# A change to a kernel

A Trainium2 kernel in raw Bass. Each change is traced through the code before it is run; then its result is given, and at the end why.

## The inputs

From the reference program:

~~~python
D_MODEL = 2048
BATCH = 1
SEQ = 256
DEPTH = 1
GRID_W = 64
CTX_LEN = 256
EPS = 1e-6
A_WIDTH = D_MODEL // 2
A_HEAD = 64
A_HEADS = A_WIDTH // A_HEAD
A_DECAY_RANK = 64
A_ICLR_RANK = 64
A_LN_EPS = 64e-5
B_WIDTH = D_MODEL // 2
B_HEADS = 4
B_KEY = B_WIDTH // 2
B_DK = B_KEY // B_HEADS
B_DV = B_WIDTH // B_HEADS
B_GATE_RANK = 16
B_GATE_NORM = 16.0
B_CHUNK = 64
IN_SIZES = (3 * A_WIDTH, A_WIDTH, 2 * A_DECAY_RANK, 2 * A_ICLR_RANK,
            B_KEY, B_KEY, B_WIDTH, B_WIDTH, 2 * B_GATE_RANK, D_MODEL, D_MODEL)
P_IN = 3 * A_WIDTH + A_WIDTH + 2 * A_DECAY_RANK + 2 * A_ICLR_RANK + 2 * B_KEY + 2 * B_WIDTH + 2 * B_GATE_RANK + 2 * D_MODEL
_first_inputs = first_inputs
_narrow_inputs = first_inputs
DEPTH_2 = 2
HEAD_DIM = 128
ROPE_THETA = 10000.0
NORM_EPS = 1e-6
A_HEADS_2 = 8
A_WIDTH_2 = A_HEADS_2 * HEAD_DIM
DIL_CONFIGS = ((128, 1), (512, 4), (2048, 16))
B_VDIM = 2 * HEAD_DIM
B_WIDTH_2 = B_HEADS * B_VDIM
Q_BLOCK = 128
C_HEADS = D_MODEL // HEAD_DIM
def setup_inputs(seed=0):
    out = dict(first_inputs(seed))
    for name, value in second_inputs(seed + 1).items():
        if name != "x":
            out[name + "_2"] = value
    return out
def setup_inputs(seed=0):
    import zlib
    import numpy as np
    out = dict(_drawn_inputs(seed))
    spreads = {}
    factors = {'norm_ab_2': 4.393, 'subln_ab_2': 8.0, 'norm_c_2': 8.0, 'final_norm_2': 2.84}
    for name, (base, spread) in spreads.items():
        noise = np.random.default_rng([zlib.crc32(name.encode()), seed]).standard_normal(out[name].shape)
        drawn = base * np.exp(spread * noise) if base else spread * noise
        out[name] = __import__('jax').numpy.asarray(drawn.astype(out[name].dtype))
    for name, factor in factors.items():
        out[name] = (out[name] * factor).astype(out[name].dtype)
    return out
~~~

## The kernel

This version passes the check below. Parts that the changes do not touch are left out, as marked.

~~~python
import itertools
import math
from contextlib import ExitStack
import concourse.bass as bass
from concourse import mybir
F32 = mybir.dt.float32
F32R = mybir.dt.float32r
ALU = mybir.AluOpType
ACT = mybir.ActivationFunctionType
AX = mybir.AxisListType
P = 128
T = 256
KT = 16
UK = 8
RING = 4
LEAD = 3
DEEP = 8
C = 64
EPS = 1e-6
LN_EPS = 64e-5
PAIRS = 8
GH = 4
DECAY = math.exp(-0.5)
WORK = 20000
KEYS_AT, SUMS_AT = 6144, 14848
U_MOD = 64
U_LORA, U_PAIR, U_GLA, U_MERGE, U_OUT, U_HEAD, U_DIFF = 4, 8, 12, 6, 2, 8, 16
S_LORA = 0
S_PAIR = S_LORA + U_LORA
S_GLA = S_PAIR + U_PAIR * PAIRS
S_MERGE = S_GLA + U_GLA * GH
S_OUT1 = S_MERGE + U_MERGE * KT
S_DIL = S_OUT1 + U_OUT * KT
S_DIFF = S_DIL + U_HEAD * 8
S_OUT2 = S_DIFF + U_DIFF * 4
S_CAUS = S_OUT2 + U_OUT * KT
# ... lines 37 to 43 stand in the diff
_n = 0
for _name, _w in (("norm_g", KT), ("b_mod", 48), ("final_g", KT), ("norm_ab", KT), ("norm_c", KT),
                  ("final_norm", KT), ("b_norm_g", 2), ("subln", 2), ("gk_b", 8), ("lam", 4), ("cond", 32)):
    PV[_name] = slice(_n, _n + _w)
    _n += _w
NPV = _n
PP = {"k": 0, "v": 9, "r": 18, "w0": 27, "a0": 29, "k_k": 31, "k_a": 32, "r_k": 33, "ln_g": 34, "ln_b": 35}
PP_W2, PP_A2, NPP = 36, 36 + P, 36 + 2 * P
CN = {}
_n = 0
for _name, _w in (("ident", P), ("mean", P), ("head", P), ("keep", 512), ("strict", 2 * C), ("incl", 2 * C),
                  ("one", 4 * C), ("merge", 4 * C), ("last", 2 * C), ("eye", C), ("gmask", 2 * P)):
    CN[_name] = slice(_n, _n + _w)
    _n += _w
NCN = _n
CN2 = {"cos": slice(0, 512), "sin": slice(512, 1024), "dil": slice(1024, 1024 + 384), "caus": slice(1408, 1408 + 384)}
NCN2 = 1408 + 384
def build(nc, stream, narrow, xT, par, pair_par, gk_w, consts, consts2, outT):
    ctx = ExitStack()
    with ctx:
        def sb(name, cols, dt=F32, parts=P):
            return ctx.enter_context(nc.sbuf_tensor(name, [parts, cols], dt))
        def sem(name):
            return ctx.enter_context(nc.semaphore(name))
        raw = [sb(f"raw{r}", UK * P).ap().rearrange("p (k n) -> p k n", k=UK) for r in range(RING)]
        whi = [sb(f"whi{r}", UK * P, F32R).ap().rearrange("p (k n) -> p k n", k=UK) for r in range(RING)]
        wlo = [sb(f"wlo{r}", UK * P, F32R).ap().rearrange("p (k n) -> p k n", k=UK) for r in range(RING)]
# ... lines 71 to 92 left out
                    handle, base = free.pop(0)
                else:
                    handle, base = sem(f"{phase}_{name}"), 1
                    fresh.append(handle)
                if "=" in name:
                    name, per = name.split("=")
                    out[name] = Count(handle, base, int(per), 1)
                else:
                    out[name] = Count(handle, base, int(per or 1), trips)
            return out
        def open_counts(sp):
            for handle in fresh:
                sp.sem_inc(handle, 1)
        def retire(old):
            free.extend((c.sem, c.end) for c in old.values())
        raw_in = [sem(f"raw_in{r}") for r in range(RING)]
        mod_used = sem("mod_used")
        hi_done = sem("hi_done")
        lo_done = sem("lo_done")
        unit_used = sem("unit_used")
# ... lines 113 to 119 stand in the diff
                eng.wait_ge(unit_used, s - (RING - 1))
        def split_hi(act, slot, s):
            if isinstance(s, int):
                rounds = s // RING + 1
            else:
                i, per, k = s
                rounds = i * (per // RING) + k // RING + 1
# ... lines 127 to 133 stand in the diff
                s = i * per + k
            pool.wait_ge(hi_done, s + 1)
            wait_used(pool, s)
            nc.gpsimd.tensor_tensor(wlo[slot], raw[slot], whi[slot].bitcast(F32), ALU.subtract).then_inc(lo_done, 1)
        def mm_unit(pe, slot, s, out, sel, k0, first, last):
            pe.wait_ge(lo_done, s + 1)
            ins = None
            for k in range(UK):
                mh, ml = ahi[:, sel, k0 + k, :], alo[:, sel, k0 + k, :]
                nc.tensor.matmul(out, whi[slot][:, k, :], mh, start=first and k == 0, stop=False)
                nc.tensor.matmul(out, whi[slot][:, k, :], ml, start=False, stop=False)
                ins = nc.tensor.matmul(out, wlo[slot][:, k, :], mh, start=False, stop=last and k == UK - 1)
            return ins.then_inc(unit_used, 1)
        def mm_tile(pe, base, i, per, k, out, sel):
            mm_unit(pe, (base + k) % RING, i * per + (base + k), out, sel, 0, True, False)
            return mm_unit(pe, (base + k + 1) % RING, i * per + (base + k + 1), out, sel, UK, False, True)
        def parts_copy(act, held, bank):
            return nc.scalar.activation(held, ps[:, bank, T:], ACT.Copy)
        def parts_sum(dve, held, bank):
            return nc.vector.tensor_tensor(ps[:, bank, 0:T], ps[:, bank, 0:T], held, ALU.add)
        def mm_wide(pe, slot, s, bank, hl, k0, first, last, tile_ready=None):
            pe.wait_ge(lo_done, s + 1)
            both_parts = ps[:, bank, :].rearrange("p (b t) -> p b t", b=2)
            ins = None
            for k in range(UK):
                if tile_ready is not None:
                    tile_ready(k0 + k)
                nc.tensor.matmul(both_parts, whi[slot][:, k, :], hl[:, :, k0 + k, :], start=first and k == 0, stop=False)
                ins = nc.tensor.matmul(ps[:, bank, 0:T], wlo[slot][:, k, :], hl[:, 0, k0 + k, :], start=False,
                                       stop=last and k == UK - 1)
            return ins.then_inc(unit_used, 1)
        def mm_wide_tile(pe, base, i, per, k, bank, hl):
            mm_wide(pe, (base + k) % RING, i * per + (base + k), bank, hl, 0, True, False)
            return mm_wide(pe, (base + k + 1) % RING, i * per + (base + k + 1), bank, hl, UK, False, True)
        both = slice(0, 2)
        work_stack = ctx.enter_context(ExitStack())
        NW = UK * NARROW
        with nc.sbuf_tensor("narrows", [P, 4, NW + P - NARROW], F32R) as narrows:
            nhi, nlo = narrows[:, 0:2], narrows[:, 2:4]
            narrow_pads = narrows[:, :, NW:]
        LWA = work_stack.enter_context(nc.sbuf_tensor("LWA", [P, 2, 512], F32))
        LG = work_stack.enter_context(nc.sbuf_tensor("LG", [32, 512], F32))
        headr = work_stack.enter_context(nc.sbuf_tensor("headr", [P, P], F32R)).ap()
        with nc.sbuf_tensor("before_keys", [P, KEYS_AT], F32), nc.sbuf_tensor("key_sums", [P, 2, 512], F32R) as key_sums:
# ... lines 178 to 183 stand in the diff
        wide = W[:, 8704:9216].rearrange("p (k c) -> p k c", c=32)
        rstd = W[:, 9216:9728]
        sq = W[:, 9728:9728 + 2048].rearrange("p (b s t) -> p b s t", b=4, s=2)
        part = W[:, 9728:9728 + 512]
        nraw = (W[:, 8448:8448 + NW], W[:, 10240:10240 + NW])
        nraw_in = [sem(f"nraw_in{n}") for n in range(2)]
        nhi_done = sem("nhi_done")
        nlo_done = sem("nlo_done")
        narrow_used = sem("narrow_used")
        s_par = sem("s_par")
        s_x = [sem(f"s_x{n}") for n in range(4)]
        s_silu = sem("s_silu")
        s_cond = sem("s_cond")
        s_cns = sem("s_cns")
        s_masks = sem("s_masks")
        s_sqa = sem("s_sqa")
        s_sqd = sem("s_sqd")
        s_sqmm = sem("s_sqmm")
        s_ms = sem("s_ms")
        s_part = sem("s_part")
# ... lines 204 to 221 left out
        LORA_LOAD = {3: (0, 1), 20: (2,), 26: (3,), 36: (S_PAIR,), 50: (S_PAIR + 1,)}
# ... lines 223 to 227 left out
                sp.wait_ge(mod_used, m - DEEP + 1)
            sp.dma_start(mraw[m % DEEP], stream[m]).then_inc(mraw_in[m % DEEP], 16)
        def sp_lora_units(sp, m):
            for s in LORA_LOAD.get(m, ()):
                if s >= RING:
                    sp.wait_ge(lo_done, s - RING + 1)
                load_unit(sp, s % RING, U_BASE + s)
            if m in NARROW_LOAD:
                n = NARROW_LOAD[m]
                if n:
                    sp.wait_ge(s_comb, 1)
                sp.dma_start(nraw[n], narrow[n]).then_inc(nraw_in[n], 16)
        def sp_start(sp):
            for n in range(4):
                k = slice(n * KT // 4, (n + 1) * KT // 4)
                sp.dma_start(xin[:, :, k, :], xT[:, :, k, :]).then_inc(s_x[n], 16)
            for m in range(DEEP):
                sp_mod_unit(sp, m)
                sp_lora_units(sp, m)
        def sp_mod(sp):
# ... lines 248 to 253 stand in the diff
            with sp.Fori(0, n // RING) as i:
                for r in range(RING):
                    sp.wait_ge(lo_done, i * RING + (base + r - RING + 1))
                    load_unit(sp, (base + r) % RING, i * RING + (U_BASE + base + r))
        def act_cond(act):
            act.dma_start(pv[:, :], par).then_inc(s_par, 16)
            act.dma_start(cns[:, 0:2 * P], consts[:, 0:2 * P]).then_inc(s_cns, 16)
            act.wait_ge(s_par, 16)
            nc.scalar.activation(small[:, 32:64], pv[:, PV["cond"]], ACT.Tanh, scale=0.5).then_inc(s_silu, 1)
        def dve_cond(dve):
            nc.vector.memset(kst_e, EPS).then_inc(s_ms, 1)
            nc.vector.memset(wide, 0.0).then_inc(s_ms, 1)
            dve.wait_ge(s_silu, 1)
            nc.vector.scalar_tensor_tensor(small[:, 32:64], small[:, 32:64], 1.0, pv[:, PV["cond"]], ALU.add, ALU.mult)\
                .then_inc(s_cond, 1)
            dve.wait_ge(s_cond, 1)
            dve.wait_ge(s_ms, 2)
            nc.vector.tensor_scalar(wide[:, :, 0:2], small[:, 32:64].rearrange("p (k c) -> p k c", c=2), 0.5, None, ALU.mult)\
                .then_inc(s_cond, 1)
# ... lines 273 to 320 left out
        def act_row(act, q):
# ... lines 322 to 324 left out
            nc.scalar.activation(row[:, q % 2, :], ps[:, 1 - q % 2, 0:P], ACT.Copy).then_inc(s_row, 1)
# ... lines 326 to 347 left out
        def dve_hl(dve, k):
            for s in range(2):
                dve.wait_ge(s_xn, 2 * k + s + 1)
                dve.wait_ge(s_hhi, 2 * k + s + 1)
                nc.vector.scalar_tensor_tensor(alo[:, s, k, :], xin[:, s, k, :], mod_v[:, k, s:s + 1],
                                               ahi[:, s, k, :].bitcast(F32), ALU.add, ALU.subtract).then_inc(s_hlo, 1)
        def act_narrow(act, n):
            act.wait_ge(nraw_in[n], 16)
            nc.scalar.activation(nhi[:, n, 0:NW], nraw[n], ACT.Copy).then_inc(nhi_done, 1)
        def act_mod(act):
# ... lines 358 to 364 left out
            nc.scalar.activation(part, ps[:, 7, :], ACT.Copy).then_inc(s_part, 1)
# ... lines 366 to 370 left out
            split_hi(act, 0, 0)
            split_hi(act, 1, 1)
            act_narrow(act, 0)
            for q in range(GROUPS):
# ... lines 375 to 377 left out
                if q == 2:
                    split_hi(act, 2, 2)
                if q == 3:
                    split_hi(act, 3, 3)
                    act_narrow(act, 1)
                if q == 4:
                    split_hi(act, S_PAIR % RING, S_PAIR)
                if q == GROUPS - 2:
                    split_hi(act, (S_PAIR + 1) % RING, S_PAIR + 1)
        def dve_mod(dve):
# ... lines 388 to 393 left out
            for q in range(GROUPS):
# ... lines 395 to 402 left out
                if q == 4:
                    dve.wait_ge(lo_done, S_PAIR)
                    dve_lo(dve, 0, 0)
                if q == GROUPS - 2:
                    dve_lo(dve, 0, 1)
        s_lcp = sem("s_lcp")
        s_pads = sem("s_pads")
        def pe_lora(pe, kt):
            half, k = kt // UK, kt % UK
            ends = dict(start=kt == 0, stop=False), dict(start=False, stop=kt == KT - 1)
            pe.wait_ge(s_hlo, 2 * kt + 2)
            if kt == 0:
                pe.wait_ge(s_pads, 1)
            pe.wait_ge(nlo_done, half + 1)
            cols = slice(NARROW * k, NARROW * k + P)
            nc.tensor.matmul(ps[:, 4, :], nhi[:, half, cols], ahi[:, :, kt, :], **ends[0])
            nc.tensor.matmul(ps[:, 4, :], nhi[:, half, cols], alo[:, :, kt, :], start=False, stop=False)
            ins = nc.tensor.matmul(ps[:, 4, :], nlo[:, half, cols], ahi[:, :, kt, :], **ends[1])
            if kt == KT - 1:
                ins.then_inc(narrow_used, 1)
            pe.wait_ge(lo_done, 2 * half + 2)
            for t in range(2):
                out, slot = ps[:, 2 + t, :], 2 * half + t
                nc.tensor.matmul(out, whi[slot][:, k, :], ahi[:, :, kt, :], **ends[0])
                nc.tensor.matmul(out, whi[slot][:, k, :], alo[:, :, kt, :], start=False, stop=False)
                ins = nc.tensor.matmul(out, wlo[slot][:, k, :], ahi[:, :, kt, :], **ends[1])
# ... lines 429 to 439 stand in the diff
            pool.wait_ge(nhi_done, n + 1)
            nc.gpsimd.tensor_tensor(nlo[:, n, 0:NW], nraw[n], nhi[:, n, 0:NW].bitcast(F32), ALU.subtract).then_inc(nlo_done, 1)
        def pool_lora(pool):
            nc.gpsimd.memset(narrow_pads.bitcast(F32), 0.0).then_inc(s_pads, 1)
            for n in range(2):
                split_lo(pool, 2 * n, 2 * n)
                split_lo(pool, 2 * n + 1, 2 * n + 1)
                pool_narrow(pool, n)
        place = [0]
        def area(cols):
            a = place[0]
            place[0] += cols
            assert place[0] <= WORK, place[0]
            return W[:, a:a + cols]
        YA = area(KT // 2 * T).rearrange("p (k t) -> p k t", t=T)
        dd = "p (d t) -> p d t"
        turns = [area(1024).rearrange(dd, d=2) for _ in range(2)]
        halves = [area(512) for _ in range(2)]
        KA = area(1024).rearrange(dd, d=2)
        assert place[0] == KEYS_AT
# ... lines 460 to 492 left out
        last = cns[:, CN["last"]].rearrange("p (d t) -> p d t", d=2)
        strict = cns[:, CN["strict"]].rearrange("p (d t) -> p d t", d=2)
        incl = cns[:, CN["incl"]].rearrange("p (d t) -> p d t", d=2)
        eye = cns[:, CN["eye"]]
        keep = cns[:, CN["keep"]]
        ORDER = ((4, 5, 6, 7, 0, 1, 2, 3), (7, 6, 5, 4, 3, 2, 1, 0))
        LEVELS = 5
        names = ("pst_in:16 hp:3 pad_k:2 pad_v:2 pad_r:1 conv_k:12 conv_v:12 conv_r:9 kk:1 kksq:1 "
                 "nrm_mm:1 lnn:1 rsn:1 kkn_ok:1 lora_mm:4 tw_ok:2 ta_ok:2 logw:1 cw:2 exps:2 ar_ok:4 dec_ok:3 "
                 "be1:1 be_ok:1 kd:1 kd2:1 ka_ok:1 rho_ok:1 bon1:1 bon_ok:1 zc:1 tz:1 z_ok:1 bonus_mm:1 bonp_ok:1 "
                 "prod_b:1 prod_a:1 prod_k:2 prod_q:2 ev_mb:2 ev_x1:2 ev_x:2 ev_mk:2 ev_q:2 "
                 "t_mm:10 xt_ev:10 y_mm:9 y_ev:9 x_mm:8 x_up:8 xtf_mm:1 xtf:2 "
                 "bt_mm:2 kt_mm:2 vt_mm:1 bt_ok:2 kt_ok:2 vt_ok:1 rhs_mm:8 rhs_ev:8 u_mm:8 u_ev:8 s_mm:7 st_ok:13 "
                 "kept:12 rho_mm:4 taken:7 out_mm:1 ys1:1 ys_ok:1 mean_mm:1 dev_ok:1 dsq:1 var_mm:1 lnv:1 rsv:1 y1:1 y2:1 pair_done:1 "
                 "kconst=3 pad_zero=3 headr=1 ksh:1 ksl:1 mh=7 ml=7 vh=7 ysq=7 bh:1 bl:1")
        R = counts("r", names, PAIRS)
        def pair_unit(j, n):
            return S_PAIR + j * U_PAIR + n
        def sp_pairs(sp):
# ... lines 512 to 518 stand in the diff
        def side(n):
            return slice(C * n, C * n + C)
        def quarter(n, d):
            return slice(C * n + H * d, C * n + H * d + H)
        def cell(h, a, b=0):
            o = (h * 4 + a * 2 + b) * C
            return slice(o, o + C)
        def chunk(c):
            return slice(C * c, C * c + C)
        H = C // 2
        def cell_x(d, h, a, e):
            o = (((h * 2 + a) * 2 + d) * 2 + e) * C
            return slice(o, o + C)
        def spaced(x, n):
            return x.rearrange("p (q g m) -> p q g m", g=16, m=1 << n)
        def halved(x, n, d):
            return x.rearrange("p (q two m) -> p q two m", two=2, m=1 << n)[:, :, d, :]
        passed = sem("passed")
# ... lines 537 to 548 stand in the diff
                    yield
        def key_bank(j):
            return 1 if j else 5
        def proj(pe, j):
            def tile(n, out, sel, per):
                for u in range(2):
                    yield from pieces(pe, pair_unit(j, n + u), out, sel, UK * u, per)
            if j:
                R["pad_v"].wait(pe, 2 * j)
            else:
                pe.wait_ge(s_root, 1)
            yield from tile(0, ps[:, key_bank(j), :], both, 1)
            if j:
                R["bonp_ok"].wait(pe, j)
            yield from tile(2, ps[:, 0, 0:T], 0, 2)
            if j:
                R["pad_k"].wait(pe, 2 * j + 2)
            yield from tile(4, ps[:, 1, :], both, 1)
            R["lnn"].wait(pe, j + 1)
            yield from tile(6, ps[:, 0, 0:T], 0, 2)
# ... lines 569 to 583 left out
        def head_sum(out, high, low):
            nc.tensor.matmul(out, headr, high, start=True, stop=False)
            return nc.tensor.matmul(out, headr, low, start=False, stop=True)
# ... lines 587 to 601 left out
        def pe_inverse(pe, i, feed):
# ... lines 603 to 711 left out
            if i:
                R["ml"].wait(pe, i)
# ... lines 714 to 849 left out
        def act_hi(act, j, n):
            s = pair_unit(j, n)
            split_hi(act, s % RING, s)
# ... lines 853 to 864 left out
        def act_pad_k(act, j):
# ... lines 866 to 868 left out
            nc.scalar.activation(padk[:, 1:5, 1:65], image(key_bank(j)), ACT.Copy).then_inc(R["pad_k"].sem, 1)
            nc.scalar.activation(padc[:, 1:257], ps[:, key_bank(j), T:], ACT.Copy).then_inc(R["pad_k"].sem, 1)
        def act_pad_r(act, j):
            act.wait_ge(unit_used, pair_unit(j, 4))
            if j:
                R["conv_r"].wait(act, j * 9)
            nc.scalar.activation(padr[:, 1:5, 1:65], image(0), ACT.Copy).then_inc(R["pad_r"].sem, 1)
        def act_pad_v(act, j):
            act.wait_ge(unit_used, pair_unit(j, 6))
            R["conv_k"].wait(act, j * 12 + 12)
            nc.scalar.activation(padk[:, 1:5, 1:65], image(1), ACT.Copy).then_inc(R["pad_v"].sem, 1)
            nc.scalar.activation(padc[:, 1:257], ps[:, 1, T:], ACT.Copy).then_inc(R["pad_v"].sem, 1)
# ... lines 881 to 888 left out
        def act_ksq(act, j):
# ... lines 890 to 894 left out
            nc.scalar.activation(key_hi, halves[j % 2], ACT.Copy).then_inc(R["ksh"].sem, 1)
        def act_ysum(act, i):
            R["out_mm"].wait(act, i + 1)
            nc.scalar.activation(ysum, ps[:, 6, 0:T], ACT.Copy).then_inc(R["ys1"].sem, 1)
# ... lines 899 to 913 left out
        def act_inverse(act, i):
            def turned(lv, d):
                R["t_mm"].wait(act, i * 10 + (lv - 1) * 2 + d + 1)
                nc.scalar.activation(XT[:, d, :], ps[:, 6, :], ACT.Copy).then_inc(R["xt_ev"].sem, 1)
            def token_beta(d):
                R["bt_mm"].wait(act, i * 2 + d + 1)
                nc.scalar.activation(tok1[:, 512 * d:512 * d + 512], ps[:, 7, :], ACT.Copy).then_inc(R["bt_ok"].sem, 1)
            def token_key(d):
                R["kt_mm"].wait(act, i * 2 + d + 1)
                nc.scalar.activation(tok2[:, 512 * d:512 * d + 512], ps[:, 7, :], ACT.Copy).then_inc(R["kt_ok"].sem, 1)
# ... lines 924 to 927 left out
            nc.scalar.activation(zt, ps[:, 0, 0:T], ACT.Copy).then_inc(R["zc"].sem, 1)
            if i:
                R["ys_ok"].wait(act, i)
                nc.scalar.activation(sum_hi, ysum, ACT.Copy).then_inc(R["mh"].sem, 1)
                act_hi(act, i + 1, 3)
                R["dev_ok"].wait(act, i)
                nc.scalar.activation(sum_hi, ydev, ACT.Square, scale=0.125).then_inc(R["vh"].sem, 1)
            else:
                R["ev_x"].wait(act, 2)
                act_hi(act, 1, 1)
                act_hi(act, 1, 2)
# ... lines 939 to 944 left out
            else:
                act_hi(act, 1, 3)
# ... lines 947 to 949 left out
            nc.scalar.activation(sum_hi, bon, ACT.Copy).then_inc(R["bh"].sem, 1)
# ... lines 951 to 961 left out
            act_hi(act, i + 1, 4)
# ... lines 963 to 969 left out
            nc.scalar.activation(VT, ps[:, 7, :].rearrange("p (c f) -> p c f", c=4), ACT.Copy).then_inc(R["vt_ok"].sem, 1)
            turned(5, 1)
        def act_scan(act, i):
            j = i + 1
            def rhs(q):
                R["rhs_mm"].wait(act, i * 8 + q + 1)
                nc.scalar.activation(RR.rearrange("p (h v) -> p h v", h=2), ps[:, 2:4, 0:C], ACT.Copy)\
# ... lines 977 to 979 left out
            def kept(q):
                R["st_ok"].wait(act, i * 13 + 2 * q - 1)
                for d in range(2):
                    nc.scalar.activation(SD[:, d, :], ST[:, q % 2, d, :], ACT.Copy, scale=decays[i % 2][:, q, d:d + 1])\
                        .then_inc(R["kept"].sem, 1)
            def solved(q):
                R["u_mm"].wait(act, i * 8 + q + 1)
                nc.scalar.activation(UU.rearrange("p (h v) -> p h v", h=2), ps[:, 2:4, C:2 * C], ACT.Copy)\
                    .then_inc(R["u_ev"].sem, 1)
            if j == PAIRS:
                for q in range(8):
                    rhs(q)
                    solved(q)
                    if q % 2 == 0:
                        act_hi(act, j, 5 + q // 2)
# ... lines 995 to 1000 left out
            act_hi(act, j, 5)
# ... lines 1002 to 1007 left out
            act_hi(act, j, 6)
            rhs(3)
            act_norm_ln(act, j)
            solved(3)
            act_norm_exp(act, j)
            act_exp_neg(act, j)
            rhs(4)
            act_exp(act, j)
            solved(4)
            act_hi(act, j, 7)
            rhs(5)
            act_hi(act, j + 1, 0)
            solved(5)
            rhs(6)
            act_pad_v(act, j)
            solved(6)
            act_hi(act, j + 1, 1)
            rhs(7)
            act_hi(act, j + 1, 2)
            solved(7)
        def act_pairs(act):
# ... lines 1029 to 1046 stand in the diff
            act_hi(act, 1, 0)
            act_pad_v(act, 0)
            for i in range(PAIRS):
                act_inverse(act, i)
                act_scan(act, i)
        def pool_pairs(pool):
            pool.wait_ge(mod_used, U_MOD)
            nc.gpsimd.memset(padk, 0.0).then_inc(R["pad_zero"].sem, 1)
            nc.gpsimd.memset(padr, 0.0).then_inc(R["pad_zero"].sem, 1)
            nc.gpsimd.memset(padc, 0.0).then_inc(R["pad_zero"].sem, 1)
            pool.wait_ge(lo_done, pair_unit(1, 1))
            with pool.Fori(0, PAIRS - 1) as i:
                for k in range(U_PAIR):
                    split_lo(pool, pair_unit(1, 1 + k) % RING, (i, U_PAIR, pair_unit(1, 1 + k)))
            for n in range(1, LEAD):
                split_lo(pool, pair_unit(PAIRS, n) % RING, pair_unit(PAIRS, n))
        def dve_lo(dve, j, n):
# ... lines 1064 to 1070 stand in the diff
            return mask.unsqueeze(1).broadcast_to([P, 8, C])
        def conv(dve, j, pad, ctx_pad, out, done, ready, weights):
            R[ready[0]].wait(dve, ready[1])
            n = 9 if ctx_pad is None else 12
            ox = out[:, 0:T].rearrange("p (y x) -> p y x", y=4)
            for k in range(9):
                win = pad[:, k // 3:k // 3 + 4, k % 3:k % 3 + 64]
                w = weights[:, k:k + 1]
                if k == 0:
                    nc.vector.tensor_scalar(ox, win, w, None, ALU.mult).then_inc(R[done].sem, 1)
                else:
                    R[done].wait(dve, j * n + (k if ctx_pad is None else k + max(0, min(k - 1, 3))))
                    nc.vector.scalar_tensor_tensor(ox, win, w, ox, ALU.mult, ALU.add).then_inc(R[done].sem, 1)
                yield
                if ctx_pad is not None and 1 <= k <= 3:
                    win = ctx_pad[:, k - 1:k + 255]
                    w = weights[:, 2 + k:3 + k]
                    oc = out[:, T:]
                    if k == 1:
                        nc.vector.tensor_scalar(oc, win, w, None, ALU.mult).then_inc(R[done].sem, 1)
# ... lines 1091 to 1094 left out
        def dve_half(dve, j):
            pp = params[j % 2]
            R["pst_in"].wait(dve, j * 16 + 16)
            if j:
                R["ta_ok"].wait(dve, j * 2)
            nc.vector.tensor_scalar(hpar[:, 0:4], pp[:, PP["w0"]:PP["w0"] + 4], 0.5, None, ALU.mult).then_inc(R["hp"].sem, 1)
            nc.vector.tensor_scalar(hpar[:, 4:5], pp[:, PP["k_a"]:PP["k_a"] + 1], 0.5, None, ALU.mult)\
                .then_inc(R["hp"].sem, 1)
            R["hp"].wait(dve, j * 3 + 2)
            nc.vector.tensor_scalar(hpar[:, 5:6], hpar[:, 4:5], -1.0, 1.0, ALU.mult, ALU.add).then_inc(R["hp"].sem, 1)
# ... lines 1105 to 1112 left out
        def dve_conv_k(dve, j):
            yield from conv(dve, j, padk, padc, kc, "conv_k", ("pad_k", j * 2 + 2), params[j % 2][:, PP["k"]:PP["k"] + 9])
        def dve_conv_r(dve, j):
            yield from conv(dve, j, padr, None, rc, "conv_r", ("pad_r", j + 1), params[j % 2][:, PP["r"]:PP["r"] + 9])
# ... lines 1117 to 1120 left out
        def dve_keys(dve, j):
            pp = params[j % 2]
            R["conv_k"].wait(dve, j * 12 + 12)
            nc.vector.tensor_scalar(kkn, kc, pp[:, PP["k_k"]:PP["k_k"] + 1], None, ALU.mult).then_inc(R["kk"].sem, 1)
        def dve_key_lo(dve, j):
            R["ksh"].wait(dve, j + 1)
            nc.vector.tensor_tensor(key_lo, halves[j % 2], key_hi.bitcast(F32), ALU.subtract).then_inc(R["ksl"].sem, 1)
# ... lines 1128 to 1153 left out
        def dve_alpha(dve, j):
# ... lines 1155 to 1158 left out
            for d in range(2):
                at, before = (slice(1, C), slice(0, C - 1)) if d == 0 else (slice(0, C - 1), slice(1, C))
                nc.vector.scalar_tensor_tensor(eight(AL[:, d, :])[:, :, at], eight(CW[:, d, :])[:, :, before], -1.0,
                                               k8[:, :, at], ALU.mult, ALU.mult).then_inc(R["ar_ok"].sem, 1)
# ... lines 1163 to 1165 left out
        def dve_rho(dve, j):
            DECS = decays[j % 2]
            R["conv_r"].wait(dve, j * 9 + 9)
# ... lines 1169 to 1174 left out
        def dve_bonus_in(dve, j):
# ... lines 1176 to 1180 left out
            R["conv_r"].wait(dve, j * 9 + 9)
# ... lines 1182 to 1203 left out
        def go(gen, n):
            for _ in range(n):
                next(gen, None)
        def dve_inverse(dve, i, conv_v):
# ... lines 1208 to 1227 left out
            if i:
                R["mh"].wait(dve, i)
                nc.vector.tensor_tensor(sum_lo, ysum, sum_hi.bitcast(F32), ALU.subtract).then_inc(R["ml"].sem, 1)
# ... lines 1231 to 1248 left out
            for lv in range(1, LEVELS):
# ... lines 1250 to 1255 left out
                if lv == 1 and i:
                    R["vh"].wait(dve, i)
                    R["ysq"].wait(dve, i)
                    nc.vector.tensor_tensor(sum_lo, ytmp, sum_hi.bitcast(F32), ALU.subtract).then_inc(R["dsq"].sem, 1)
                if lv == 2 and i:
                    dve_gated(dve, i - 1)
                if lv == 3:
                    R["bh"].wait(dve, i + 1)
                    nc.vector.tensor_tensor(sum_lo, bon, sum_hi.bitcast(F32), ALU.subtract).then_inc(R["bl"].sem, 1)
                go(conv_v, 2 if lv <= 2 else 4)
# ... lines 1266 to 1275 left out
            if i + 1 < PAIRS:
                dve_half(dve, i + 1)
# ... lines 1278 to 1288 left out
        def dve_scan(dve, i):
            j = i + 1
            if j < PAIRS:
                conv_k, conv_r, conv_v = dve_conv_k(dve, j), dve_conv_r(dve, j), dve_conv_v(dve, j)
# ... lines 1293 to 1309 left out
            go(conv_k, 5)
            state(0)
            go(conv_k, 7)
            dve_keys(dve, j)
            state(1)
            dve_decay(dve, j)
            dve_key_lo(dve, j)
            state(2)
            go(conv_r, 7)
            state(3)
            go(conv_r, 2)
            dve_norm_k(dve, j)
            dve_beta(dve, j)
            dve_kd(dve, j)
            state(4)
            dve_keyed(dve, j)
            dve_keyed_ways(dve, j)
            state(5)
            dve_alpha(dve, j)
            dve_scaled_keys(dve, j)
            state(6)
            dve_rho(dve, j)
# ... lines 1332 to 1358 stand in the diff
            dve_keyed(dve, 0)
            dve_lo(dve, 1, 0)
            dve_kd(dve, 0)
            dve_keyed_ways(dve, 0)
            dve_scaled_keys(dve, 0)
            dve_bonus_in(dve, 0)
            conv_v = dve_conv_v(dve, 0)
            for i in range(PAIRS):
                dve_inverse(dve, i, conv_v)
                if i == PAIRS - 1:
                    dve_gate_weights(dve, 0)
                conv_v = dve_scan(dve, i)
        place[0] = 2048
        YB = area(KT // 2 * T).rearrange("p (k t) -> p k t", t=T)
        VF = area(1024)
        GL = area(1024).rearrange(dd, d=2)
        GE = area(1024).rearrange(dd, d=2)
        GC = area(1024).rearrange(dd, d=2)
        QD = area(512).rearrange(dd, d=2)
        KI = area(512).rearrange(dd, d=2)
# ... lines 1379 to 1392 left out
        free.extend(((mod_used, U_MOD), (s_sqa, KT // 2), (s_sqd, KT // 2), (s_sqmm, KT), (s_xn, 2 * KT),
                     (s_hhi, 2 * KT), (s_hlo, 2 * KT), (s_turn, GROUPS), (s_row, GROUPS), (s_mod, 2 * GROUPS), (s_gm, GROUPS), (s_par, 16), (s_cns, 16),
                     (nhi_done, 2), (nlo_done, 2), (narrow_used, 1), (s_silu, 1), (s_cond, 3), (s_ms, 2), (s_part, 1), (s_comb, 1), (s_root, 1),
                     (s_rstd, 1), (s_lcp, 3), (s_pads, 1), (s_masks, 16)))
# ... lines 1397 to 1406 left out
        def y_high(act, n):
            k = Y_PARTS[n]
            nc.scalar.activation(ahi[:, 1, k, :], y16[:, k, :], ACT.Copy).then_inc(M["yhi"].sem, 1)
        def y_low(dve, n):
            k = Y_PARTS[n]
            M["yhi"].wait(dve, n + 1)
            nc.vector.tensor_tensor(alo[:, 1, k, :], y16[:, k, :], ahi[:, 1, k, :].bitcast(F32), ALU.subtract)\
# ... lines 1414 to 1521 left out
        def act_gla(act):
            for i in range(GH):
                def hi(*ks):
                    for k in ks:
                        s = S_GLA + i * U_GLA + k
                        split_hi(act, s % RING, s)
                def values(n):
# ... lines 1529 to 1531 left out
                    nc.scalar.activation(VF[:, 512 * n:512 * n + 512], ps[:, (1, 3)[n], :], ACT.Copy).then_inc(G["vf_ok"].sem, 1)
# ... lines 1533 to 1578 left out
                nc.scalar.activation(VTG.rearrange("p c f -> p (c f)"), ps[:, 5:7, :].rearrange("p b n -> p (b n)"),
                                     ACT.Copy).then_inc(G["vt_ok"].sem, 1)
                G["kst_mm"].wait(act, i + 1)
                nc.scalar.activation(KST.rearrange("p d c f -> p (d c f)"), ps[:, 2:4, :].rearrange("p b n -> p (b n)"),
                                     ACT.Copy).then_inc(G["kst_ok"].sem, 1)
# ... lines 1584 to 1608 left out
        def dve_gla(dve):
# ... lines 1610 to 1614 left out
            for i in range(GH):
# ... lines 1616 to 1622 left out
                nc.vector.tensor_tensor(GL, GL, GE, ALU.subtract).then_inc(G["gl2"].sem, 1)
# ... lines 1624 to 1629 left out
                for d in range(2):
                    g3 = GC[:, d, :].rearrange("p (c t) -> p c t", t=C)
                    e = C - 1 if d == 0 else 0
                    nc.vector.tensor_tensor(KS[:, d, :].rearrange("p (c t) -> p c t", t=C),
                                            g3[:, :, e:e + 1].broadcast_to([P, 8, C]), g3, ALU.subtract)\
# ... lines 1635 to 1692 left out
        def act_ysplit(act):
            split_hi(act, (S_MERGE + LEAD) % RING, S_MERGE + LEAD)
# ... lines 1695 to 1697 left out
            split_hi(act, (S_MERGE + 1 + LEAD) % RING, S_MERGE + 1 + LEAD)
# ... lines 1699 to 1701 left out
        XR = ctx.enter_context(nc.sbuf_tensor("XR", [P, KT, T], F32))
        cns2 = sb("cns2", NCN2)
        V = ctx.enter_context(nc.sbuf_tensor("V", [P, 5648], F32))
        mix_stack = ExitStack()
        mhl = mix_stack.enter_context(nc.sbuf_tensor("mhl", [P, 2, KT, T], F32R))
        mhi, mlo = mhl[:, 0], mhl[:, 1]
        graw = [mix_stack.enter_context(nc.sbuf_tensor(f"graw{u}", [P, UK * P], F32)).ap()
# ... lines 1709 to 1738 left out
        def act_merge(act):
            with act.Fori(0, KT // 2) as i:
                def hi(*ks):
                    for k in ks:
                        split_hi(act, (S_MERGE + k + LEAD) % RING, (i, 12, S_MERGE + k + LEAD))
                for n in range(2):
# ... lines 1745 to 1754 left out
                    nc.scalar.activation(mhi[:, bass.ds(2 * i + n, 1), :].rearrange("p a t -> p (a t)"), mx[:, n, :],
                                         ACT.Copy).then_inc(M["mhi"].sem, 1)
# ... lines 1757 to 1763 left out
        def sp_merge(sp):
            with sp.Fori(0, KT // 2) as i:
                for r in range(2 * U_MERGE):
                    sp.wait_ge(lo_done, i * (2 * U_MERGE) + (S_MERGE + r - RING + 1))
                    load_unit(sp, (S_MERGE + r) % RING, i * (2 * U_MERGE) + (U_BASE + S_MERGE + r))
# ... lines 1769 to 1783 left out
        def dve_merge(dve):
            with dve.Fori(0, KT // 2) as i:
                for n in range(2):
# ... lines 1787 to 1810 left out
                    nc.vector.tensor_tensor(mlo[:, nsl, :].rearrange("p a t -> p (a t)"), mx[:, n, :],
                                            mhi[:, nsl, :].rearrange("p a t -> p (a t)").bitcast(F32), ALU.subtract)\
# ... lines 1813 to 1819 left out
        def out_phase(name, base, gate, hl, ready, gain, width, split, act_then):
# ... lines 1821 to 1840 left out
            def act_(act):
                def hi(i, k):
                    split_hi(act, (base + k + LEAD) % RING, (i, RING, base + k + LEAD))
# ... lines 1844 to 1883 left out
            def dve_(dve):
                nc.vector.memset(ps[:, 7, 0:width], 0.0).then_inc(N["acc"].sem, 1)
                def pair(i, last=False):
                    for n in range(2):
# ... lines 1888 to 1901 left out
                        if split:
                            done.wait(dve, i * 2 + n + 1)
                            N["hhi"].wait(dve, i * 2 + n + 1)
                            nc.vector.scalar_tensor_tensor(alo[:, 0, gsl, :].rearrange("p a t -> p (a t)"), x, gain[:, gsl],
                                                           ahi[:, 0, gsl, :].rearrange("p a t -> p (a t)").bitcast(F32),
                                                           ALU.mult, ALU.subtract).then_inc(N["hlo"].sem, 1)
# ... lines 1908 to 1939 left out
        VD = ctx.enter_context(nc.sbuf_tensor("VD", [P, 10240], F32))
# ... lines 1941 to 1999 left out
        def dve_lam(dve):
            L["lex"].wait(dve, 1)
            nc.vector.tensor_tensor(lamv[:, 4:5], lamv[:, 3:4], lamv[:, 2:3], ALU.subtract).then_inc(L["d"].sem, 1)
# ... lines 2003 to 2037 left out
        def head_phase(name, base, heads, maskname, y0, out, ready, scale, pe_between, residual):
# ... lines 2039 to 2041 left out
            def pe_(pe):
                def unit(i, k, k0):
                    mm_wide(pe, (base + k) % RING, i * U_HEAD + (base + k), 0, acts[:, :, 0], k0, k0 == 0, k0 > 0)
# ... lines 2045 to 2080 left out
            def act_(act):
                with act.Fori(0, heads) as i:
                    def hi(*ks):
                        for k in ks:
                            split_hi(act, (base + k + LEAD) % RING, (i, U_HEAD, base + k + LEAD))
                    for b in range(2):
# ... lines 2087 to 2090 left out
                        for h in range(2):
                            nc.scalar.activation(ps[64 * h:64 * h + 64, b, T:], ps[64 - 64 * h:128 - 64 * h, b, 0:T], ACT.Copy)\
# ... lines 2093 to 2107 left out
                    nc.scalar.activation(vt.rearrange("p c f -> p (c f)"), ps[:, 5, 0:T], ACT.Copy).then_inc(A["vt_ok"].sem, 1)
                    A["pt_mm"].wait(act, i + 1)
                    nc.scalar.activation(pt, ps[:, 4, 0:3 * P], ACT.Copy).then_inc(A["pt_ok"].sem, 1)
# ... lines 2111 to 2114 left out
                    nc.scalar.activation(ahi[:, 1, bass.ds(i + y0, 1), :].rearrange("p a t -> p (a t)"), yv, ACT.Copy)\
                        .then_inc(A["yhi"].sem, 1)
                    hi(9, 10)
            def dve_(dve):
                def body(i, first=False):
# ... lines 2120 to 2172 left out
                    nc.vector.tensor_tensor(alo[:, 1, nsl, :].rearrange("p a t -> p (a t)"), yv,
                                            ahi[:, 1, nsl, :].rearrange("p a t -> p (a t)").bitcast(F32), ALU.subtract)\
# ... lines 2175 to 2189 left out
        def diff_phase(name, base, heads, y0, scale):
# ... lines 2191 to 2197 left out
            def pe_(pe):
                def unit(i, k, k0):
                    mm_wide(pe, (base + k) % RING, i * U_DIFF + (base + k), 0, acts[:, :, 0], k0, k0 == 0, k0 > 0)
                def body(i, more):
                    def tile(k):
                        mm_wide_tile(pe, base, i, U_DIFF, k, k // 2 % 4, acts[:, :, 0])
                    def wide(k, k0):
                        mm_wide(pe, (base + k) % RING, i * U_DIFF + (base + k), 3, acts[:, :, 0], k0, k0 == 0, k0 > 0)
# ... lines 2206 to 2252 left out
            def act_(act):
                with act.Fori(0, heads) as i:
                    def hi(*ks):
                        for k in ks:
                            split_hi(act, (base + k + LEAD) % RING, (i, U_DIFF, base + k + LEAD))
                    def turned(n):
# ... lines 2259 to 2262 left out
                        for h in range(2):
                            nc.scalar.activation(ps[64 * h:64 * h + 64, n, T:], ps[64 - 64 * h:128 - 64 * h, n, 0:T], ACT.Copy)\
# ... lines 2265 to 2290 left out
                    nc.scalar.activation(vt2.rearrange("p c f -> p (c f)"), ps[:, 7, :], ACT.Copy)\
# ... lines 2292 to 2295 left out
                    nc.scalar.activation(pt, ps[:, 6, 0:3 * P], ACT.Copy).then_inc(B["pt_ok"].sem, 1)
# ... lines 2297 to 2310 left out
                    nc.scalar.activation(ahi[:, 1, bass.ds(2 * i + y0, 2), :].rearrange("p a t -> p (a t)"), yv2, ACT.Copy)\
                        .then_inc(B["yhi"].sem, 1)
                    hi(18)
            def dve_(dve):
                with dve.Fori(0, heads) as i:
# ... lines 2316 to 2378 left out
                    nc.vector.tensor_tensor(alo[:, 1, nsl, :].rearrange("p a t -> p (a t)"), yv2,
                                            ahi[:, 1, nsl, :].rearrange("p a t -> p (a t)").bitcast(F32), ALU.subtract)\
# ... lines 2381 to 2519 left out
def kernel(x, c, ctx, c_ctx, w_mod, b_mod, norm_g, w_in, conv_w, a_w0, a_w2, a_a0, a_a2, a_k_k, a_k_a,
# ... lines 2521 to 2532 left out
    def woven(*parts):
        parts = [p.reshape(n, -1, P, UK * P) for p, n in parts]
        return np.concatenate(parts, 1).reshape(-1, P, UK * P)
# ... lines 2536 to 2580 left out
    arrays = {k: np.ascontiguousarray(v) for k, v in arrays.items()}
    nc = bacc.Bacc("TRN2", target_bir_lowering=False, num_devices=1)
    args = [nc.dram_tensor(n, a.shape, F32, kind="ExternalInput").ap() for n, a in arrays.items()]
# ... lines 2584 to 2587 left out
~~~

## The check

Each version is built for the chip and then run in the instruction-level simulator with its race detector on. The run must end, and the outputs must be finite and agree with the reference within bounds. A version can fail by a data race, a semaphore race, a deadlock, NaN or inf, wrong values, a read of memory that it has not written, or a refusal by the build. The simulator fills memory that was never written with NaN and refuses most reads of bytes that still belong to an earlier tile. The race detector takes semaphore waits and drains, with what follows from them, as order. Queue order serves between TensorE's matmuls and transposes, except in the row-tile case below; on another engine it does not order a compute instruction's write after an earlier compute instruction's read, whatever the distance. It also counts as data races, when nothing orders them, two engines on one PSUM bank and 32-partition quadrant, reads included; two matmuls from different row tiles of one tiling mode into one bank and quadrant; and two Pool instructions in which different Q7 cores both read or both write the same 16 partitions, the cores being counted from each operand's start partition. A wait on an engine's compute instruction covers its earlier compute instructions. Most reads of SBUF or PSUM bytes last written under another tensor's name are refused, padding included.

## Change 1, to the kernel above

~~~diff
--- before.py
+++ after.py
@@ -37,7 +37,8 @@
 S_OUT3 = S_CAUS + U_HEAD * 16
 S_END = S_OUT3 + U_OUT * KT
 NARROW = 32
-USED_FOR = {S_PAIR + 2: 4, S_PAIR + 3: 5}
+EARLY_AT = {S_PAIR + 2: 9728, S_PAIR + 3: 11776}
+USED_FOR = {S_PAIR + 4: 3, S_PAIR + 6: 4, S_PAIR + 7: 5}
 U_BASE = U_MOD
 GATE = U_BASE + S_END
 PV = {}
@@ -113,7 +114,11 @@
         def load_unit(sp, slot, unit):
             sp.dma_start(raw[slot].rearrange("p k n -> p (k n)"), stream[bass.ds(unit, 1)].rearrange("a p n -> (a p) n")
                          if not isinstance(unit, int) else stream[unit]).then_inc(raw_in[slot], 16)
+        def parts_of(s):
+            return early_parts[s] if s in EARLY_AT else (whi[s % RING], wlo[s % RING])
         def wait_used(eng, s):
+            if isinstance(s, int) and s in EARLY_AT:
+                return
             if isinstance(s, int) and s in USED_FOR:
                 eng.wait_ge(unit_used, USED_FOR[s])
             elif not isinstance(s, int) or s >= RING:
@@ -127,7 +132,8 @@
                 s = i * per + k
             act.wait_ge(raw_in[slot], rounds * 16)
             wait_used(act, s)
-            nc.scalar.activation(whi[slot], raw[slot], ACT.Copy).then_inc(hi_done, 1)
+            high = parts_of(s)[0] if isinstance(s, int) else whi[slot]
+            nc.scalar.activation(high, raw[slot], ACT.Copy).then_inc(hi_done, 1)
         def split_lo(pool, slot, s):
             if not isinstance(s, int):
                 i, per, k = s
@@ -178,6 +184,10 @@
             key_hi, key_lo = key_sums[:, 0], key_sums[:, 1]
         with nc.sbuf_tensor("before_sums", [P, SUMS_AT], F32), nc.sbuf_tensor("head_sums", [P, 2, T], F32R) as head_sums:
             sum_hi, sum_lo = head_sums[:, 0], head_sums[:, 1]
+        early_parts = {}
+        for s, at in EARLY_AT.items():
+            with nc.sbuf_tensor(f"before_parts{s}", [P, at], F32), nc.sbuf_tensor(f"parts{s}", [P, 2, UK, P], F32R) as parts:
+                early_parts[s] = parts[:, 0], parts[:, 1]
         W = work_stack.enter_context(nc.sbuf_tensor("W", [P, WORK], F32))
         xin = W[:, 0:2 * KT * T].rearrange("p (s k t) -> p s k t", s=2, k=KT)
         row = W[:, 8192:8448].rearrange("p (q n) -> p q n", q=2)
@@ -248,6 +258,10 @@
             for m in range(DEEP, U_MOD):
                 sp_mod_unit(sp, m)
                 sp_lora_units(sp, m)
+            for n in range(2, 5):
+                s = S_PAIR + n
+                sp.wait_ge(lo_done, s - RING + 1)
+                load_unit(sp, s % RING, U_BASE + s)
             sp.dma_start(cns[:, 2 * P:], consts[:, 2 * P:]).then_inc(s_masks, 16)
             sp.wait_ge(mod_used, U_MOD)
         def sp_loop(sp, base, n):
@@ -429,11 +443,12 @@
                 if k == UK - 1:
                     ins.then_inc(unit_used, 1)
         def act_lora(act):
+            act.wait_ge(nlo_done, 2)
+            for n in range(2, 5):
+                split_hi(act, (S_PAIR + n) % RING, S_PAIR + n)
             act.wait_ge(narrow_used, 1)
             act.wait_ge(unit_used, 4)
             nc.scalar.activation(LWA[:, 0, :], ps[:, 2, :], ACT.Tanh).then_inc(s_lcp, 1)
-            split_hi(act, (S_PAIR + 2) % RING, S_PAIR + 2)
-            split_hi(act, (S_PAIR + 3) % RING, S_PAIR + 3)
             act.wait_ge(unit_used, 5)
             nc.scalar.activation(LWA[:, 1, :], ps[:, 3, :], ACT.Copy).then_inc(s_lcp, 1)
         def pool_narrow(pool, n):
@@ -512,7 +527,7 @@
             for i in range(PAIRS):
                 if i < 2:
                     sp.dma_start(params[i], pair_par[i]).then_inc(R["pst_in"].sem, 16)
-                for n in range(0 if i else 2, U_PAIR):
+                for n in range(0 if i else 5, U_PAIR):
                     s = pair_unit(i, n)
                     sp.wait_ge(lo_done, s - RING + 1)
                     load_unit(sp, s % RING, U_BASE + s)
@@ -537,12 +552,13 @@
         def apart(pe):
             pe.sem_inc(passed, 1)
         def pieces(pe, s, out, sel, k0, per):
+            high, low = parts_of(s)
             pe.wait_ge(lo_done, s + 1)
             for k in range(UK):
                 mh, ml = ahi[:, sel, k0 + k, :], alo[:, sel, k0 + k, :]
-                nc.tensor.matmul(out, whi[s % RING][:, k, :], mh, start=k0 + k == 0, stop=False)
-                nc.tensor.matmul(out, whi[s % RING][:, k, :], ml, start=False, stop=False)
-                ins = nc.tensor.matmul(out, wlo[s % RING][:, k, :], mh, start=False, stop=k0 + k == KT - 1)
+                nc.tensor.matmul(out, high[:, k, :], mh, start=k0 + k == 0, stop=False)
+                nc.tensor.matmul(out, high[:, k, :], ml, start=False, stop=False)
+                ins = nc.tensor.matmul(out, low[:, k, :], mh, start=False, stop=k0 + k == KT - 1)
                 if k == UK - 1:
                     ins.then_inc(unit_used, 1)
                 if (k + 1) % per == 0:
@@ -1029,18 +1045,17 @@
             R["pad_zero"].wait(act, 3)
             act_pad_k(act, 0)
             act_tanh_w(act, 0)
-            act_hi(act, 0, 4)
+            act_hi(act, 0, 5)
             nc.scalar.activation(LG[:, :], ps[0:32, 4, :], ACT.Copy).then_inc(s_lcp, 1)
             act_exp_neg(act, 0)
             act_tanh_a(act, 0)
             act_exp(act, 0)
-            act_hi(act, 0, 5)
+            act_hi(act, 0, 6)
             act_pad_r(act, 0)
-            act_hi(act, 0, 6)
+            act_hi(act, 0, 7)
             act.wait_ge(s_masks, 16)
             nc.scalar.activation(headr, headw, ACT.Copy).then_inc(R["headr"].sem, 1)
             act_ksq(act, 0)
-            act_hi(act, 0, 7)
             R["kconst"].wait(act, 3)
             act_norm_ln(act, 0)
             act_norm_exp(act, 0)
@@ -1064,7 +1079,8 @@
             s = pair_unit(j, n)
             dve.wait_ge(hi_done, s + 1)
             wait_used(dve, s)
-            nc.vector.tensor_tensor(wlo[s % RING], raw[s % RING], whi[s % RING].bitcast(F32), ALU.subtract).then_inc(lo_done, 1)
+            high, low = parts_of(s)
+            nc.vector.tensor_tensor(low, raw[s % RING], high.bitcast(F32), ALU.subtract).then_inc(lo_done, 1)
         def eight(v):
             return v.rearrange("p (c t) -> p c t", c=8)
         def bc8(mask):
@@ -1332,27 +1348,26 @@
             dve_bonus_in(dve, j)
             return conv_v
         def dve_pairs(dve):
-            dve.wait_ge(s_masks, 16)
             nc.vector.memset(kst_[:, 0:1], 1e-12).then_inc(R["kconst"].sem, 1)
             nc.vector.memset(kst_[:, 1:2], LN_EPS).then_inc(R["kconst"].sem, 1)
             nc.vector.memset(kst_[:, 2:3], 1.0).then_inc(R["kconst"].sem, 1)
-            dve_half(dve, 0)
             dve_lo(dve, 0, 2)
             dve_lo(dve, 0, 3)
+            dve_half(dve, 0)
+            dve_lo(dve, 0, 4)
             conv_k = dve_conv_k(dve, 0)
-            go(conv_k, 2)
+            go(conv_k, 4)
+            dve.wait_ge(s_masks, 16)
             dve_decay(dve, 0)
-            dve_lo(dve, 0, 4)
-            go(conv_k, 6)
             dve_lo(dve, 0, 5)
-            go(conv_k, 5)
+            go(conv_k, 9)
             dve_keys(dve, 0)
+            dve_lo(dve, 0, 6)
             conv_r = dve_conv_r(dve, 0)
-            go(conv_r, 3)
+            go(conv_r, 1)
             dve_key_lo(dve, 0)
-            dve_lo(dve, 0, 6)
-            go(conv_r, 7)
             dve_lo(dve, 0, 7)
+            go(conv_r, 9)
             dve_norm_k(dve, 0)
             dve_alpha(dve, 0)
             dve_beta(dve, 0)
~~~

### Trace

1. The hunks in order.
 - Constants: `EARLY_AT = {6: 9728, 7: 11776}` (S_PAIR is 4), and `USED_FOR` becomes {8: 3, 10: 4, 11: 5}.
 - `parts_of` is new, and `wait_used` returns at once for units 6 and 7.
 - `split_hi` writes `parts_of(s)[0]` for integer s.
 - Two F32R tensors `parts6` and `parts7` are overlaid on W.
 - `sp_mod` loads units 6, 7, 8 before the masks DMA, and `sp_pairs` starts at n = 5.
 - `act_lora` waits `nlo_done` 2, then splits 6, 7, 8 first.
 - `pieces` and `dve_lo` take `parts_of`.
 - `act_pairs` shifts its splits, to 5, 6, 7.
 - `dve_pairs` moves the `s_masks` wait, `dve_half`, the low halves and the convolution steps.

2. Sizes. Each `parts` tensor is 2·8·128 = 2048 words, so unit 6 lies at W columns 9728 to 11776 and unit 7 at 11776 to 13824. Both end below `WORK` = 20000. The prefix tensor is entered and left again before W is allocated, in the form `key_sums` uses, so no space is added. `parts[:, 0]` is [128, 8, 128], matching `raw[slot]`. ScalarE writes the high part, VectorE the low part and TensorE reads both, all in SBUF, with F32R as in `whi` and `wlo`.

3. Are hi and lo counts still in unit order? ACT splits 0, 1, 2, 3, 4, 5 in `act_mod`, then 6, 7, 8 in `act_lora`, then 9, 10, 11 and `act_hi(act, 1, 0)` = 12. The low halves run 0 to 3 on Pool, 4 and 5 in `dve_mod`, then 6, 7, 8, 9, 10, 11, 12 on DVE, with Pool held by `pool.wait_ge(lo_done, pair_unit(1, 1))` = 13. Each `lo_done >= s + 1` therefore names the right unit.

4. Raw ring. SP loads 6 after `lo_done` 3, 7 after 4 and 8 after 5, into slots 2, 3, 0. Unit 4 was slot 0's previous holder, and its low half makes the count 5. Units 9, 10, 11 wait for 6, 7, 8. `split_hi` for 8 expects 8 // 4 + 1 = 3 rounds, 48, which is the third load of slot 0. No unit is loaded twice, since `sp_pairs` now starts at 5.

5. Does `USED_FOR[8] = 3` let ACT overwrite `whi[0]` while unit 4 is being multiplied? The default would be 5. In the earlier code units 6 and 7 waited 4 and 5 for slots 2 and 3, and `act_lora` takes bank 2 at `unit_used` 4 and bank 3 at 5. So an increment besides the four lora units comes by 5, and the raised counts put it ahead of unit 2. It is unit 4: its low half is made at q == 4 in `dve_mod`, and its K half is 0 to 7. The inferred order is 0, 1, 4, 2, 3, then 5. Count 3 then closes `whi[0]`. The PE interleaving itself is left out.

6. The same order checks the rest. Unit 10 in slot 2 now follows unit 2, since 6 lives apart, and unit 2 is count 4. Unit 11 follows unit 3, count 5. Unit 9 takes the default 6, which is unit 5. Unit 12 takes 9: units 6, 7, 8 are counts 7, 8, 9. Every printed constant agrees.

7. Who used columns 9728 to 11776 before? `sq`, `part` (9728 to 10240) and `nraw[1]` (10240 to 10496). SP waits `s_comb` before loading `nraw[1]`, and `act_narrow` waits for that load, so ACT stands after the use of `part`. ACT's own read of `nraw[1]` and Pool's read in `pool_narrow` are both closed by the new `act.wait_ge(nlo_done, 2)`, since Pool waits `nhi_done` 2 before its second subtraction. A queue does not order a write after another engine's read. The low part on DVE comes after `hi_done` 7, which carries the chain.

8. Columns 11776 to 13824: `mraw` is declared in left-out lines; 8·1024 words from 11776 would fit in 20000. If it is there, slots 0 and 1 last hold units 56 and 57. ACT enters `act_lora` after the group loop, whose `act_row` copies evacuate matmul results, so these matmuls appear to be finished. The exact waits are left out.

9. Who writes those columns after the split, while PE still reads units 6 and 7? The pair buffers between 7168 and 14848 are in left-out lines 460 to 492. `padr` work begins with `act.wait_ge(unit_used, pair_unit(j, 4))` = 8, which is both early units done, but `conv_k` and `dve_decay` can write sooner. The printed lines show no overlap; this remains the open risk. Reading under the right name is sound: `parts6` and `parts7` are written whole before `pieces` reads them.

10. Removed `s_masks` wait at the head of `dve_pairs`. Does `conv_k` or `dve_half` read the masks? They read `params` (guarded by `pst_in`), the pads and their own outputs, not `cns`. `dve_decay`, the first later candidate, follows the moved wait. `conv_k` writes after `pad_k`, which ACT raises only past its own `pad_zero` wait, and that in turn follows `mod_used` 64 on Pool.

11. Deadlock test. ACT at unit 8 needs raw 48 (from `lo_done` 5) and count 3, both from the modulation phase. DVE does 6, 7, 8 needing only `act_lora`. ACT's unit 10 needs `lo_done` 7 and count 4. `act_pad_r` needs count 8; PE has lows 6 and 7 early. Unit 11 needs `lo_done` 8. DVE's low 9 needs hi 10, before ACT's `act_exp_neg`; `dve_decay` precedes it, so `cw` does not wait on it. `dve_lo(dve, 0, 6)` needs hi 11, before `act_pad_r`. `dve_key_lo` needs `ksh`, whose ACT predecessors include `act_pad_r` and hi 12; neither needs a DVE action behind `dve_key_lo`. `conv_r`'s first step waits only `pad_r`. No cycle shows.

12. Step counts: `go` gives `conv_k` 4 + 9 = 13 calls for 12 operations, and `conv_r` 1 + 9 = 10 for 9. Both finish before `dve_keys` and `dve_norm_k`.

13. Weighing: no certain fault is printed. The riskiest new access is ACT writing `parts6` over `nraw[1]`, closed by `act.wait_ge(nlo_done, 2)`. The residual is a race of a hidden pair buffer with PE's reads of the overlay. The forecast is a pass.

Verdict before the run: it passes the check (chance of passing: 75 in 100).

### Result

The version failed with a semaphore race.

~~~text
SemaphoreRace: SP (I-297) increments semaphore 147:r_pst_in from 17 to 33 and is not ordered after DVE (I-4086)'s wait for it >= 17, which can be met by SP (I-290) (incremented it to 17) and also by this update: on hardware the wait may pass after either.
~~~

## Trying a fix

`dve_half(dve, 0)` waits `R["pst_in"]` for 1 + 16 = 17, DVE's I-4086. SP's I-290 is the load of `params[0]`, raising it to 17; I-297 is the load of `params[1]`, raising it to 33. Before I-297 SP waits only for units 9, 10 and 11: `lo_done` 6, 7 and 8. Formerly `dve_half` preceded `dve_lo(dve, 0, 2)` and `dve_lo(dve, 0, 3)`, the sources of counts 7 and 8, so those waits ordered it. The change moved `dve_half` behind both. A repair can place the second DMA after DVE's wait. Count 9 comes from `dve_lo(dve, 0, 4)`, after `dve_half`, and SP already waits for it before unit 12. Taking that wait before the parameter load keeps the new DVE order.

~~~diff
--- before.py
+++ after.py
@@ -526,4 +526,6 @@
         def sp_pairs(sp):
             for i in range(PAIRS):
+                if i == 1:
+                    sp.wait_ge(lo_done, pair_unit(i, 0) - RING + 1)
                 if i < 2:
                     sp.dma_start(params[i], pair_par[i]).then_inc(R["pst_in"].sem, 16)
~~~

`pair_unit(1, 0) - RING + 1` is 9. DVE reaches that count only past its `pst_in` wait, so the increment to 33 is ordered. No deadlock is added: `dve_lo(dve, 0, 4)` needs `hi_done` 9 and `unit_used` 3, and pair 0 needs only `params[0]`. The load of unit 12 has the same wait. What remains is a fault this one hid, chiefly a left-out pair buffer over `parts6` or `parts7`. A pass is more likely than not. Chance of passing: 71 in 100.

The patched version passed the check.

The run confirms that ordering the `params[1]` load after DVE's `pst_in` wait removes the race and that no second fault shows; the patched version was not run on a chip. The patch cures the fault and keeps the change's DVE order. It gives up the issue of `params[1]` before the low half of unit 8. An SP wait on the first `R["hp"]` increment, which follows the same DVE wait, would also supply the order; no run tested it.

## Why change 1 failed

The rule behind the message: a wait is a race if a later increment that is ordered neither after it nor after the increments it counted can also meet it. In the original kernel, `dve_half(dve, 0)` came before the low half whose `lo_done` count released the second parameter DMA, so that count proved the wait had passed.

A chip could be harmed. The Trainium skill's DMA page says a DMA's 16 increments come from engines finishing independently, and that two DMAs in flight on one semaphore can fill the count early. DVE could then read `params[0]` before all of it landed.

The trace in hindsight. Step 10 went wrong. It closed the moved `dve_half` with "`params` (guarded by `pst_in`)", taking the wait as sound without asking which increments could meet it or what had ordered the second one. No step tested a moved wait against the later increments of its semaphore.

The facts were at hand. Step 4 had recorded that "Units 9, 10, 11 wait for 6, 7, 8", and step 3 that `lo_done` follows unit order. Reading `if i < 2:` in `sp_pairs` with those numbers was enough.

Step 11 also said DVE makes the low halves of 6, 7 and 8 "needing only `act_lora`". That skips `dve_half`, which stands between 7 and 8 and waits on `pst_in`. Its absence of a cycle still stands, since `params[0]` is issued before SP's waits there.

Step 13's "no certain fault is printed" is false too: the DMA's releasing waits and the new place of `dve_half` are both in printed lines.

Step 9 is wrong that `padr` work begins with ACT's wait for 8: Pool zeroes `padr` in `pool_pairs`, where the only wait before it is the one on `mod_used`. That slip bears on the overlay, not on this failure. The patched version keeps the overlay, slots and counts of steps 2 to 9, and its run showed no fault in them.

To carry over. When a change moves a wait past an instruction that increments another semaphore, find who waits on that increment and whether it then issues the next DMA on the moved wait's own semaphore. Either the wait stays ahead of the increment that releases that DMA, or the DMA is released by an increment that comes after the wait. A DMA that is issued only after the increments that the wait counted have all arrived is safe as well.
